# A change to a kernel

A Trainium2 kernel in Tile. Each change is traced through the code before it is run; then its result is given, and at the end why.

## The inputs

From the reference program:

~~~python
D_MODEL = 1024
BATCH = 1
SEQ = 128
DEPTH = 2
DEC_BATCH = 1
DEC_SEQ = 256
PAST_LEN = 128
GRID_W = 64
HEAD_DIM = 64
BRANCH_W = D_MODEL // 2
GLA_HEADS = 4
GLA_DV = BRANCH_W // GLA_HEADS
GLA_DK = GLA_DV // 2
GLA_LOWRANK = 16
GLA_TAU = 16.0
GLA_CHUNK = 32
SWA_Q_HEADS = BRANCH_W // HEAD_DIM
SWA_KV_HEADS = 2
SWA_GROUP = SWA_Q_HEADS // SWA_KV_HEADS
SWA_WINDOW = 128
SWA_BLOCK = 128
NA_HEADS = BRANCH_W // HEAD_DIM
NA_ROWS = 8
NA_COLS = 16
MLP_HIDDEN = 4 * D_MODEL
ROPE_BASE = 10000.0
EPS = 1e-6
Q_BLOCK = 128
SPLIT_SIZES = (
    GLA_HEADS * GLA_DK, GLA_HEADS * GLA_DK, GLA_HEADS * GLA_DV, GLA_HEADS * GLA_DV,
    GLA_LOWRANK, GLA_LOWRANK,
    SWA_Q_HEADS * HEAD_DIM, SWA_KV_HEADS * HEAD_DIM, SWA_KV_HEADS * HEAD_DIM,
    NA_HEADS * HEAD_DIM, NA_HEADS * HEAD_DIM, NA_HEADS * HEAD_DIM,
    D_MODEL, D_MODEL, D_MODEL,
)
IN_W = sum(SPLIT_SIZES)
kernel_name = "hybrid_prefix_diffusion_trunk_step"
~~~

The reference program's inputs, by name, type and shape:

~~~text
x_prompt: float32 [1, 128, 1024]
x_sample: float32 [1, 256, 1024]
state_gla: float32 [1, 2, 2, 4, 64, 128]
cache_swa_k: float32 [1, 2, 128, 2, 64]
cache_swa_v: float32 [1, 2, 128, 2, 64]
cache_na_k: float32 [1, 2, 128, 8, 64]
cache_na_v: float32 [1, 2, 128, 8, 64]
c: float32 [1, 1024]
c_ctx: float32 [1024]
w_mod: float32 [2, 1024, 6144]
b_mod: float32 [2, 6144]
norm1: float32 [2, 1024]
norm2: float32 [2, 1024]
w_in: float32 [2, 1024, 6944]
w_a2_f: float32 [2, 16, 256]
b_a_f: float32 [2, 256]
w_a2_b: float32 [2, 16, 256]
b_a_b: float32 [2, 256]
gla_onorm: float32 [2, 128]
qn_swa: float32 [2, 64]
kn_swa: float32 [2, 64]
sink_swa: float32 [2, 8]
qn_na: float32 [2, 64]
kn_na: float32 [2, 64]
rpb_na: float32 [2, 8, 15, 31]
w_pa: float32 [2, 512, 1024]
w_pb: float32 [2, 512, 1024]
w_pc: float32 [2, 512, 1024]
w_o: float32 [2, 1024, 1024]
w_fc1: float32 [2, 1024, 4096]
w_fc2: float32 [2, 4096, 1024]
~~~

## The kernel

This version passes the check below. Parts that the changes do not touch are left out, as marked.

~~~python
from contextlib import ExitStack
import numpy as np
import concourse.bass as bass
import concourse.tile as tile
from concourse import mybir
from concourse._compat import with_exitstack
F32 = mybir.dt.float32
F32R = mybir.dt.float32r
U8 = mybir.dt.uint8
I32 = mybir.dt.int32
AF = mybir.ActivationFunctionType
ALU = mybir.AluOpType
AX = mybir.AxisListType
D = 1024
KT = 8
T = 384
DEPTH = 2
HID = 4096
EPS = 1e-6
BIG = 1.0e30
LEVELS = (64, 32, 16, 8, 4, 2, 1)
OFF = dict(aq=0, ak=256, av=512, ar=1024, al=1536, bq=1568, bk=2080, bv=2208, cq=2336, ck=2848, cv=3360)
GOFF = dict(a=3872, b=4896, c=5920)
CONDS = ((0, slice(0, 128)), (1, slice(128, 384)))
_PAR = [("c", 16)]
# ... lines 26 to 28 left out
PAR = {}
_o = 0
for _n, _w in _PAR:
    PAR[_n] = slice(_o, _o + _w)
    _o += _w
NPAR = _o
@with_exitstack
def trunk_kernel(ctx: ExitStack, tc: tile.TileContext, A: dict):
    nc = tc.nc
    PSUM = bass.MemoryType.PSUM
    pers = ctx.enter_context(tc.tile_pool(name="pers", bufs=1))
    wpool = ctx.enter_context(tc.tile_pool(name="wpool", bufs=3))
    small = ctx.enter_context(tc.tile_pool(name="small", bufs=4))
    npool = ctx.enter_context(tc.tile_pool(name="npool", bufs=1))
    pmm = ctx.enter_context(tc.tile_pool(name="pmm", bufs=4, space=PSUM))
    pbx = ctx.enter_context(tc.tile_pool(name="pbx", bufs=3, space=PSUM))
    pmd = ctx.enter_context(tc.tile_pool(name="pmd", bufs=1, space=PSUM))
    dram = ctx.enter_context(tc.tile_pool(name="dram", bufs=1, space=bass.MemoryType.DRAM))
    def act(out, in_, func=AF.Copy, **kw):
        return nc.scalar.activation(out=out, in_=in_, func=func, **kw)
    def behind(later, earlier):
        tc.add_manual_dep(getattr(later, "ins", later), getattr(earlier, "ins", earlier).name,
                          mybir.DependencyInfo(mybir.DependencyClass.NoSync, mybir.DependencyReason.DATA), reason="issue order")
    def tt(out, a, b, op):
        nc.vector.tensor_tensor(out=out, in0=a, in1=b, op=op)
    def stt(out, a, s, b, op0, op1):
        nc.vector.scalar_tensor_tensor(out=out, in0=a, scalar=s, in1=b, op0=op0, op1=op1)
    def ts(out, a, s1, op0, s2=None, op1=None):
        if op1 is None:
            nc.vector.tensor_scalar(out, a, s1, None, op0=op0)
        else:
            nc.vector.tensor_scalar(out, a, s1, s2, op0=op0, op1=op1)
    def mm(out, lhsT, rhs, start=True, stop=True):
        nc.tensor.matmul(out, lhsT, rhs, start=start, stop=stop)
    def mid(ap, n):
        p, m = ap.shape
        return ap.rearrange("p (o m) -> p o m", o=1).to_broadcast([p, n, m])
    def last(ap, n):
        p, m = ap.shape
        return ap.rearrange("p (m o) -> p m o", o=1).to_broadcast([p, m, n])
    def load(name, shape, dt=F32):
        t = pers.tile(shape, dt, name=name)
        nc.sync.dma_start(out=t, in_=A[name])
        return t
    par = load("par", [128, NPAR])
    ident = load("ident", [128, 128])
    def P(n):
        return par[:, PAR[n]]
    xt = {}
    def alloc_x(ct):
        return pers.tile([128, T], F32, tag=f"x{ct}", name=f"x{ct}")
    xdram = dram.tile([D, T], F32, name="xdram")
    def load_x(ct, src):
        xt[ct] = alloc_x(ct)
        nc.sync.dma_start(out=xt[ct], in_=src[ct * 128:(ct + 1) * 128, :])
    ones = pers.tile([128, 256], F32, name="ones")
    nc.vector.memset(ones, 1.0)
    sT = pers.tile([128, KT, 32], F32, name="sT")
    nc.gpsimd.memset(sT, 0.0)
    th = small.tile([128, 16], F32, tag="s16", name="th")
    act(th, P("c"), AF.Tanh, scale=0.5)
    stt(th, th, 1.0, P("c"), ALU.add, ALU.mult)
    ts(sT[:, :, 0:2], th.rearrange("p (k c) -> p k c", c=2), 0.5, ALU.mult)
    consts = {}
    def late_consts():
        consts["swam"] = load("swam", [128, 2, T])
        for name, shape in (("lvl", [128, len(LEVELS) * 32]), ("colok", [128, 64])):
            r = wpool.tile([128, 1024], F32, tag="raw", name="mraw", bufs=NRAW)[:, :shape[1]]
            nc.sync.dma_start(out=r, in_=A[name])
            consts[name] = pers.tile(shape, U8, name=name)
            nc.vector.tensor_copy(consts[name], r)
        consts["lvl"] = consts["lvl"].rearrange("p (l t) -> p l t", t=32)
        consts["rope"] = load("rope", [128, 2, 2, 64])
        consts["tb"] = []
        for i in range(2):
            t_ = pers.tile([128, 640], F32, name=f"tb{i}")
            nc.gpsimd.memset(t_, 0.0)
            nc.gpsimd.memset(t_[:, 128:512], -BIG)
            consts["tb"].append(t_)
    def rstd(ss, n, inv):
        xe = small.tile([128, 32], F32, tag="rx", name="rx", bufs=2)[:, :n]
        y = small.tile([128, 32], F32, tag="ry", name="ry", bufs=2)[:, :n]
        t = small.tile([128, 32], F32, tag="rt", name="rt", bufs=2)[:, :n]
        ts(xe, ss, inv, ALU.mult, EPS, ALU.add)
        ts(y.bitcast(I32), xe.bitcast(I32), -0.5, ALU.mult, 1597463007.0, ALU.add)
        for _ in range(3):
            tt(t, y, y, ALU.mult)
            stt(t, t, -0.5, xe, ALU.mult, ALU.mult)
            stt(y, t, 1.5, y, ALU.add, ALU.mult)
        return y
    class Unit:
        alloc = None
        pre = None
        def __init__(self, srcs, comp, split=True, needs=()):
            self.srcs, self.comp, self.split, self.needs = srcs, comp, split, needs
        def load(self):
            if self.alloc:
                self.raw = self.alloc()
            else:
                self.raw = wpool.tile([128, 1024], F32, tag="raw", name="raw", bufs=NRAW)
            for dst, src in self.srcs:
                nc.sync.dma_start(out=dst(self.raw), in_=src)
        def cut(self):
            if not self.split:
                return
            self.hi = wpool.tile([128, 1024], F32R, tag="whi", name="whi", bufs=NHI)
            self.lo = wpool.tile([128, 1024], F32R, tag="wlo", name="wlo", bufs=NHI)
            n = self.n
            act(self.hi[:, :n], self.raw[:, :n])
            tt(self.lo[:, :n], self.raw[:, :n], self.hi[:, :n], ALU.subtract)
    units = []
    def add_unit(srcs, comp, n=1024, split=True, needs=()):
        u = Unit(srcs, comp, split, needs)
        u.n = n
        units.append(u)
    modcol = [pers.tile([128, 48, 2], F32, name=f"modcol{l}") for l in range(DEPTH)]
    a1 = [pers.tile([128, KT, 2], F32, name=f"a1_{l}") for l in range(DEPTH)]
    a2 = [pers.tile([128, KT, 2], F32, name=f"a2_{l}") for l in range(DEPTH)]
    g1 = [pers.tile([128, KT, 2], F32, name=f"g1_{l}") for l in range(DEPTH)]
    mdst = {}
    def mod_cols(l, acc, n, pt, dst, bias):
        for i in range(n):
            nc.tensor.transpose(pt[:, i, :], acc[:, i * 128:(i + 1) * 128], ident)
        v = pt.rearrange("p n (j r) -> p n r j", j=4)[:, :, 0:2, :]
        nc.vector.tensor_reduce(out=dst, in_=v, axis=AX.X, op=ALU.add)
        tt(dst, dst, last(bias, 2), ALU.add)
    def mod_done(l, cc):
        if cc in (3, 9):
            d, n = (a1, f"n1{l}") if cc == 3 else (a2, f"n2{l}")
            stt(d[l], modcol[l][:, 4 * cc - 4:4 * cc + 4, :], 1.0, last(P(n), 2), ALU.add, ALU.mult)
        if cc == 5:
            ts(g1[l], modcol[l][:, 16:24, :], 0.5, ALU.mult)
    def mod_pe(l, cc, acc_alloc, raw_alloc=None):
        w = A["w_mod"][l].rearrange("(k p) n -> p k n", p=128)
        out = []
        for u in range(4):
            def comp(un, u=u):
                if u == 0:
                    mdst["ps"] = pmd.tile([128, 512], F32, tag="md", name="md")
                ps = mdst["ps"]
                for i in range(2):
                    kt = 2 * u + i
                    j = kt % 4
                    mm(ps[32 * j:32 * j + 32, :], sT[:, kt, :], un.raw[:, i * 512:(i + 1) * 512], kt < 4, kt >= 4)
                if u == 3:
                    acc = acc_alloc()
                    act(acc, ps)
                    pc = pbx.tile([128, 4, 128], F32, tag="bx", name="pc")
                    c4 = slice(4 * cc, 4 * cc + 4)
                    mod_cols(l, acc, 4, pc, modcol[l][:, c4, :], P(f"bm{l}")[:, c4])
                    mod_done(l, cc)
            src = w[:, 2 * u:2 * u + 2, cc * 512:(cc + 1) * 512]
            un = Unit([(lambda r: r.rearrange("p (k n) -> p k n", k=2), src)], comp, split=False)
            un.n = 1024
            un.alloc = raw_alloc
            out.append(un)
        return out
    def mod_dve(l, cc, alloc, raw_alloc=None):
        w = A["w_mod"][l].rearrange("(k p) n -> p k n", p=128)
        out = []
        for u in range(4):
            def comp(un, u=u):
                if u == 0:
                    mdst["acc"] = [alloc(c) for c in range(2)]
                acc = mdst["acc"]
                for i in range(2):
                    kt = 2 * u + i
                    wv = un.raw[:, i * 512:(i + 1) * 512]
                    for c in range(2):
                        s_ = sT[:, kt, c:c + 1]
                        if kt == 0:
                            ts(acc[c], wv, s_, ALU.mult)
                        else:
                            stt(acc[c], wv, s_, acc[c], ALU.mult, ALU.add)
                if u == 3:
                    c4 = slice(4 * cc, 4 * cc + 4)
                    m = modcol[l][:, c4, :]
                    for c in range(2):
                        pc = pmd.tile([128, 4, 128], F32, tag="md", name="md")
                        for i in range(4):
                            nc.tensor.transpose(pc[:, i, :], acc[c][:, i * 128:(i + 1) * 128], ident)
                        nc.vector.tensor_reduce(out=m[:, :, c], in_=pc, axis=AX.X, op=ALU.add)
                    tt(m, m, last(P(f"bm{l}")[:, c4], 2), ALU.add)
                    mod_done(l, cc)
            src = w[:, 2 * u:2 * u + 2, cc * 512:(cc + 1) * 512]
            un = Unit([(lambda r: r.rearrange("p (k n) -> p k n", k=2), src)], comp, split=False)
            un.n = 1024
            un.alloc = raw_alloc
            out.append(un)
        return out
    def mod_first(kt, raws, acc_alloc):
        w = A["w_mod"][0].rearrange("(k p) n -> p k n", p=128)
        class U:
            needs, n, pre = (), 0, None
            def load(self):
                self.raw = []
                for s_ in range(2):
                    r = raws(s_)
                    nc.sync.dma_start(out=r, in_=w[:, :, s_ * D + kt * 128:s_ * D + kt * 128 + 128])
                    self.raw.append(r)
            def cut(self):
                pass
            def comp(self, _):
                ps = mdst["first"][:, 0:2, :]
                for s_ in range(2):
                    for k in range(KT):
                        j = k % 4
                        mm(ps[32 * j:32 * j + 32, s_, :], sT[:, k, :], self.raw[s_][:, k, :], k < 4, k >= 4)
                acc = acc_alloc()[:, 0:256]
                act(acc, ps.rearrange("p s n -> p (s n)"))
                pt = mdst["first"][:, 2:4, :]
                m = modcol[0][:, 0:16, :].rearrange("p (s k) c -> p k s c", s=2)[:, kt]
                mod_cols(0, acc, 2, pt, m, P("bm0")[:, 0:16].rearrange("p (s k) -> p k s", s=2)[:, kt])
                stt(a1[0][:, kt, :], m[:, 1, :], 1.0, P("n10")[:, kt:kt + 1].to_broadcast([128, 2]), ALU.add, ALU.mult)
        return U()
    nst = {}
    def norm_acc(ct):
        sq = npool.tile([128, T], F32, tag="nsq", name="nsq", bufs=2)
        act(sq, xt[ct], AF.Square)
        if ct == 0:
            nst["acc"] = npool.tile([128, T], F32, tag="nacc", name="nacc", bufs=1)
            nc.vector.tensor_copy(nst["acc"], sq)
        elif ct < KT - 1:
            tt(nst["acc"], nst["acc"], sq, ALU.add)
        if ct < KT - 2:
            return
        src = nst["acc"] if ct == KT - 2 else sq
        ps = pbx.tile([128, 4], F32, tag="bx", name="nss")
        for t in range(3):
            mm(ps[:, t:t + 1], src[:, t * 128:(t + 1) * 128], ones[:, 0:1])
        if ct == KT - 2:
            nst["ss"] = small.tile([128, 4], F32, tag="nss", name="nsum", bufs=1)
            ts(nst["ss"][:, 0:3], ps[:, 0:3], 1.0 / D, ALU.mult, EPS, ALU.add)
        else:
            nst["ps"] = ps
    hs = {}
    def norm_head():
        n = small.tile([128, 16], F32, tag="nch", name="nch", bufs=1)
        xe, y, xh, t = n[:, 0:3], n[:, 4:7], n[:, 8:11], n[:, 12:15]
        stt(xe, nst["ps"][:, 0:3], 1.0 / D, nst["ss"][:, 0:3], ALU.mult, ALU.add)
        ts(y.bitcast(I32), xe.bitcast(I32), -0.5, ALU.mult, 1597463007.0, ALU.add)
        ts(xh, xe, -0.5, ALU.mult)
        for _ in range(3):
            for c in range(3):
                c1 = slice(c, c + 1)
                stt(t[:, c1], y[:, c1], xh[:, c1], y[:, c1], ALU.mult, ALU.mult)
            stt(y, t, 1.5, y, ALU.add, ALU.mult)
        pr = pbx.tile([128, T], F32, tag="bx", name="nrs")
        for c in range(3):
            mm(pr[:, c * 128:(c + 1) * 128], y[:, c:c + 1].to_broadcast([128, 128]), ident)
        rs = npool.tile([128, T], F32, tag="nacc", name="nrb", bufs=1)
        act(rs, pr)
        nst["pr"], nst["rs"] = pr, rs
    def new_h():
        hs["hh"] = pers.tile([128, KT, T + 2], F32R, tag="hh", name="hh")
        hs["hl"] = pers.tile([128, KT, T + 2], F32R, tag="hl", name="hl")
    def scaled(ct, sc, sh):
        if ct == 0:
            new_h()
        hh, hl = hs["hh"], hs["hl"]
        for c, s_ in CONDS:
            act(hh[:, ct, s_], xt[ct][:, s_], AF.Copy, scale=sc[:, ct, c:c + 1])
            stt(hl[:, ct, s_], xt[ct][:, s_], sc[:, ct, c:c + 1], hh[:, ct, s_], ALU.mult, ALU.subtract)
        if ct == KT - 1:
            act(hh[:, :, T:], sh)
            tt(hl[:, :, T:], sh, hh[:, :, T:], ALU.subtract)
    def norm_kt(kt, sc, sh, halloc):
        hh, hl = hs["hh"][:, kt, :T], hs["hl"][:, kt, :T]
        u = npool.tile([128, T], F32, tag="nsq", name="nu", bufs=2)
        tt(u, xt[kt], nst["pr"] if kt == 0 else nst["rs"], ALU.mult)
        h = halloc()
        for c, s_ in CONDS:
            act(hh[:, s_], u[:, s_], AF.Identity, scale=sc[:, kt, c:c + 1], bias=sh[:, kt, c:c + 1])
            ts(h[:, s_], u[:, s_], sc[:, kt, c:c + 1], ALU.mult, sh[:, kt, c:c + 1], ALU.add)
        tt(hl, h, hh, ALU.subtract)
    tasks = []
    done = set()
    fronts = set()
    def spawn(name, gen, front=False):
        if front:
            k = 0
            while k < len(tasks) and tasks[k][0] in fronts:
                k += 1
            tasks.insert(k, (name, gen))
            fronts.add(name)
        else:
            tasks.append((name, gen))
    def step(width=None):
        for name, gen in tasks[:width or WIDTH]:
            try:
                next(gen)
            except StopIteration:
                tasks.remove((name, gen))
                done.add(name)
    def drain(names):
        n = 0
        while not all(x in done for x in names):
            step()
            n += 1
            assert n < 100000
    def run(us, rate):
        la_load, la_cut = LA
        n = len(us)
        for i in range(-la_load, n):
            if i + la_load < n:
                us[i + la_load].load()
            if 0 <= i + la_cut < n and i + la_cut >= 0:
                us[i + la_cut].cut()
            if i >= 0:
                u = us[i]
                if u.needs:
                    drain(u.needs)
                if u.pre:
                    u.pre()
                u.comp(u)
                for _ in range(int((i + 1) * rate) - int(i * rate)):
                    step()
    def feat_units(w, c0, nk, xin, evac, first_needs=(), nc_=2, n=T):
# ... lines 347 to 351 left out
        for u in range(nu):
            def comp(un, u=u):
                hh, hl = xin()
                for c in range(nc_):
                    if u == 0:
                        stt_[c] = pmm.tile([128, n], F32, tag="mm", name="mmf")
                    ps = stt_[c]
                    for i in range(kk):
                        kt = kk * u + i
                        a = i * wid + c * 128
                        wh, wl = un.hi[:, a:a + 128], un.lo[:, a:a + 128]
                        mm(ps, wh, hh(kt), kt == 0, False)
                        mm(ps, wh, hl(kt), False, False)
                        mm(ps, wl, hh(kt), False, kt == nk - 1)
                    if u == nu - 1:
                        evac(c, ps)
# ... lines 368 to 373 left out
    def tok_units(l, pieces, evac):
# ... lines 375 to 378 left out
        for u in range(4):
            def comp(un, u=u):
                for t in range(3):
                    if u == 0:
                        stt_[t] = pmm.tile([128, 512], F32, tag="mm", name="mmt")
                    ps = stt_[t][:, :wid]
                    for i in range(2):
                        kt = 2 * u + i
                        a = hs["hh"][:, kt, t * 128:(t + 1) * 128]
                        b = hs["hl"][:, kt, t * 128:(t + 1) * 128]
                        wh, wl = un.hi[:, i * wid:(i + 1) * wid], un.lo[:, i * wid:(i + 1) * wid]
                        mm(ps, a, wh, kt == 0, False)
                        mm(ps, a, wl, False, False)
                        mm(ps, b, wh, False, kt == KT - 1)
                    if u == 3:
                        evac(t, ps)
# ... lines 395 to 404 left out
    def h_in():
        hh, hl = hs["hh"], hs["hl"]
        return (lambda k: hh[:, k, :T]), (lambda k: hl[:, k, :T])
    def z_in():
        hh, hl = hs["hh"], hs["hl"]
        return (lambda k: hh[:, k, :]), (lambda k: hl[:, k, :])
    def x_update(l, ct, ps, gate):
        for c, s in CONDS:
            stt(xt[ct][:, s], ps[:, s], gate[:, ct, c:c + 1], xt[ct][:, s], ALU.mult, ALU.add)
    def mixer(l, mp):
        M = {}
        us = []
        def mt(shape, tag, bufs, name, dt=F32):
            return mp.tile(shape, dt, tag=tag, name=name, bufs=bufs)
        def t2(name, n=512):
            return mt([128, 512], "t2", 4, name)[:, :n]
        def t3(name):
            return mt([128, 770], "t3", 6, name)
        def w25(name):
            return mt([128, 640], "w25", 4, name)
        def bx(shape, name):
            return pbx.tile(shape, F32, tag="bx", name=name)
# ... lines 427 to 440 left out
        def new_oT(m):
            M["oTh" + m] = mt([128, 4, T], "oTh", 2, "oTh", F32R)
            M["oTl" + m] = mt([128, 4, T], "oTl", 2, "oTl", F32R)
# ... lines 444 to 473 left out
        def b_norm():
            ss = small.tile([128, 32], F32, tag="ss", name="ss", bufs=2)
# ... lines 476 to 520 left out
        def c_norm(zs, isk):
            ss = small.tile([128, 32], F32, tag="ss", name="ss", bufs=2)
# ... lines 523 to 546 left out
        def attn_prompt(m):
# ... lines 548 to 554 left out
            for half, ps in enumerate(pss):
                r = slice(64 * half, 64 * half + 64)
                mx = small.tile([128, 8], F32, tag="mx", name="mx")
# ... lines 558 to 564 left out
                dn = small.tile([128, 8], F32, tag="dn", name="dn")
# ... lines 566 to 587 left out
        def attn_pair(m, j):
# ... lines 589 to 606 left out
            mxs = [small.tile([128, 4], F32, tag="mx2", name="mx2") for _ in range(2)]
# ... lines 608 to 618 left out
            for half, (r, h, sc, mx) in enumerate(zip(rows, heads, scs, mxs)):
                dn = small.tile([128, 2], F32, tag="dn2", name="dn2")
# ... lines 621 to 629 left out
                for t in range(2):
                    ts(sc[:, t, 0:T], sc[:, t, 0:T], dn[:, t:t + 1], ALU.mult)
                yield
                pT = t3("pT")[:, :768].rearrange("p (c q) -> p c q", c=3)
                for t in range(2):
                    pp = bx([128, 3, 128], "pp")
                    for c in range(3):
                        s = c if (m == "B" or t == 0) else (c + 2) % 3
                        nc.tensor.transpose(pp[:, s, :], sc[:, t, c * 128:(c + 1) * 128], ident)
                    act(pT[:, :, t * 128:(t + 1) * 128], pp)
                pv.append((r, 64 * half if m == "B" else 64 * h, pT))
                yield
            po = bx([128, 256], "po")
            for c in range(3):
                for r, o, pT in pv:
                    mm(po[r, :], M["v" + m][:, 1 + c, o:o + 64], pT[:, c, :], c == 0, c == 2)
            act(M["oTh" + m][:, j, 128:T], po)
            tt(M["oTl" + m][:, j, 128:T], po, M["oTh" + m][:, j, 128:T], ALU.subtract)
            yield
        def gla_pre():
            ps = bx([32, T], "pal")
            for t in range(3):
                nc.tensor.transpose(ps[:, t * 128:(t + 1) * 128], M["al"][:, t, :], ident)
            alT = t2("alT", T)[0:32, :]
            act(alT, ps)
            yield
            wa2 = t2("wa2")[0:32, :]
            nc.sync.dma_start(out=wa2, in_=A["wa2"][l])
            FP = mt([128, 2, 2, T], "qTB", 1, "FP")
            e = []
            for d in range(2):
                e.append(t3("e")[:, :768].rearrange("p (a t) -> p a t", a=2))
                for p in range(2):
                    ps = bx([128, T], "pz")
                    i = 2 * d + p
                    mm(ps, wa2[:, i * 128:(i + 1) * 128], alT)
                    b = P(f"ba{l}")[:, i:i + 1]
                    act(e[d][:, p, :], ps, AF.Abs, bias=b)
                    ts(FP[:, d, p, :], ps, b, ALU.add, 0.0, ALU.min)
                    yield
            ex = [act(e[d], e[d], AF.Exp, scale=-1.0) for d in range(2)]
            ln = [act(e[d], e[d], AF.Ln, bias=1.0) for d in range(2)]
            behind(ln[0], ex[1])
            yield
            tot = mt([128, 2], "tot", 1, "tot")
            for d in range(2):
                tt(e[d], FP[:, d], e[d], ALU.subtract)
                for p in range(2):
                    L = e[d][:, p, :]
                    F = FP[:, d, p, :]
                    for c0, n in ((0, 128), (128, 256)):
                        if d == 0:
                            nc.vector.tensor_tensor_scan(F[:, c0:c0 + n], ones[:, 0:n], L[:, c0:c0 + n], 0.0, op0=ALU.mult, op1=ALU.add)
                        else:
                            nc.vector.memset(F[:, c0:c0 + 1], 0.0)
                            nc.vector.tensor_tensor_scan(F[:, c0 + 1:c0 + n], ones[:, 0:n - 1], L[:, c0:c0 + n - 1], 0.0, op0=ALU.mult, op1=ALU.add)
                    if d == 1:
                        tt(tot[:, p:p + 1], F[:, T - 1:T], L[:, T - 1:T], ALU.add)
                yield
            M["FP"], M["tot"] = FP, tot
        def gla_main():
            qa, ka = M["aqk"][:, 0:2, :], M["aqk"][:, 2:4, :]
            FP = M["FP"]
# ... lines 693 to 700 left out
            As = [As5[:, i] for i in range(3)]
            def products(Q, K, t, put, c0=0, s=None):
                s = t if s is None else s
                ps = [bx([128, 2, 128], "pA") for _ in range(2)]
                for g in range(2):
                    for hp in range(2):
                        r = slice(64 * hp, 64 * hp + 64)
                        mm(ps[hp][:, g, :], K[r, g, s * 128 - c0:s * 128 - c0 + 128], Q[r, g, t * 128 - c0:t * 128 - c0 + 128])
                for hp in range(2):
                    put(hp, ps[hp])
            Ac = [mt([128, 6, 32], f"Ac{hp}", 1, "Ac") for hp in range(2)]
            def blocks(Q, K, w, x):
                ps = [bx([128, 6, w], "pA") for _ in range(2)]
                for i in range(6):
                    for hp in range(2):
                        r = slice(64 * hp, 64 * hp + 64)
                        for k in range(128 // w):
                            s0, t0 = (i // 2 * 128 + w * k_ for k_ in (k, k ^ x))
                            mm(ps[hp][w * k:w * k + w, i, :], K[r, i % 2, s0:s0 + w], Q[r, i % 2, t0:t0 + w])
                return ps
            def place(src, w, x, put):
                for hp in range(2):
                    for k in range(128 // w):
                        r, c = slice(w * k, w * k + w), w * (k ^ x)
                        put(As5[r, 0:3, hp, :, c:c + w], src[hp][r].rearrange("p (t g) w -> p t g w", g=2))
            for hp, ps in enumerate(blocks(qa, ka, 32, 0)):
                act(Ac[hp], ps, AF.Copy, scale=2.0)
            yield
            def decay(b):
                E = []
                nb = 768 // (2 * b)
                for d in range(2):
                    v = FP[:, d, :, :].rearrange("p a (n w) -> p (a n) w", w=2 * b)
                    ref = v[:, :, b - 1 + d:b + d].to_broadcast([128, nb, 2 * b])
                    dv = t3("dd")[:, :768].rearrange("p (n w) -> p n w", w=2 * b)
                    tt(dv, v, ref, ALU.subtract)
                    act(dv[:, :, 0:b], dv[:, :, 0:b], AF.Exp, scale=-1.0 / 16)
                    act(dv[:, :, b:], dv[:, :, b:], AF.Exp, scale=1.0 / 16)
                    E.append(dv)
                return E
            E = decay(LEVELS[0])
            yield
            for li, b in enumerate(LEVELS):
                Q, K = t3("Q")[:, :768], t3("K")[:, :768]
# ... lines 745 to 752 left out
                if li + 1 < len(LEVELS):
                    E = decay(LEVELS[li + 1])
# ... lines 755 to 763 left out
            E = []
# ... lines 765 to 772 left out
            Q, K = (t3("Q")[:, :512].rearrange("p (a t) -> p a t", a=2) for _ in range(2))
# ... lines 774 to 785 left out
            QS = []
            for d in range(2):
# ... lines 788 to 790 left out
                else:
                    tb_ = small.tile([128, 2], F32, tag="tots", name="tots")
# ... lines 793 to 798 left out
            KS = t3("ks")[:, :512].rearrange("p (d a t) -> p d a t", d=2, a=2)
            fb = small.tile([128, 2], F32, tag="tots", name="fb")
# ... lines 801 to 826 left out
            for t in range(3):
# ... lines 828 to 839 left out
                ss = small.tile([128, 32], F32, tag="ss", name="ss", bufs=2)
# ... lines 841 to 854 left out
        def after(names, gen):
            while not all(n in done for n in names):
                yield
            yield from gen
        N = lambda s: f"{s}.{l}"
# ... lines 860 to 862 left out
            nc.vector.tensor_copy(M["vB"][:, t, :], ps[:, 160:288])
# ... lines 864 to 872 left out
        def ev_cq(t, ps):
            if t == 0:
                drain([N(f"bn{i}") for i in range(3)])
            cqk[t] = w25("cq")[:, :512]
            act(cqk[t], ps)
            if t == 2:
                spawn(N("cq"), c_norm(dict(cqk), False), front=FRONT)
        def ev_ck(t, ps):
            if t == 0:
                drain([N(f"cq{i}") for i in range(3)])
            cqk[t] = w25("ck")[:, :512]
            nc.vector.tensor_copy(cqk[t], ps)
            if t == 2:
                spawn(N("ck"), c_norm(dict(cqk), True), front=FRONT)
        def ev_cv(t, ps):
            act(M["vC"][:, t, :], ps)
            if t == 0:
                nc.gpsimd.dma_start(out=A["o_na_v"][l], in_=M["vC"][:, 0, :])
            if t == 2:
                new_oT("C")
                spawn(N("aCp"), after([N("ck0")], attn_prompt("C")))
                for j in range(4):
                    spawn(N(f"aC{j}"), after([N(f"ck{i}") for i in range(3)], attn_pair("C", j)))
                spawn(N("gpre"), after([N("aBp")] + [N(f"aB{j}") for j in range(4)], gla_pre()))
        M["sr"] = {}
        def ev_ar(t, ps):
            s = t2("srt")
            act(s, ps, AF.Tanh, scale=0.5)
            M["sr"][t] = w25("sr")[:, :512]
            stt(M["sr"][t], s, 1.0, ps, ALU.add, ALU.mult)
        def ev_aqk(i, ps):
            if i == 0:
                M["aqk"] = mt([128, 4, T], "aqk", 1, "aqk")
            act(M["aqk"][:, i, :], ps, AF.Copy, scale=0.125 if i < 2 else 1.0)
        if l == 0:
            fps = {}
            for kt in range(KT):
                def comp(un, kt=kt):
                    if kt == 0:
                        for c in range(4):
                            fps[c] = pmm.tile([128, T], F32, tag="mm", name="mmf")
                        for t in range(3):
                            fps[4 + t] = bx([128, 512], "mmt")
                    hh, hl = hs["hh"][:, kt, :T], hs["hl"][:, kt, :T]
                    for c in range(4):
                        wh, wl = un.hi[:, c * 128:(c + 1) * 128], un.lo[:, c * 128:(c + 1) * 128]
                        mm(fps[c], wh, hh, kt == 0, False)
                        mm(fps[c], wl, hh, False, False)
                        mm(fps[c], wh, hl, False, kt == KT - 1)
                        if kt == KT - 1:
                            ev_aqk(c, fps[c])
                    for t in range(3):
                        c = slice(t * 128, (t + 1) * 128)
                        ps = fps[4 + t]
                        wh, wl = un.hi[:, 512:1024], un.lo[:, 512:1024]
                        mm(ps, hh[:, c], wh, kt == 0, False)
                        mm(ps, hh[:, c], wl, False, False)
                        mm(ps, hl[:, c], wh, False, kt == KT - 1)
                        if kt == KT - 1:
                            qk[t] = w25("qk")
                            (act if t != 1 else nc.vector.tensor_copy)(qk[t][:, 0:512], ps)
# ... lines 934 to 939 left out
        else:
            def ev_aqk_z(i, ps):
                if i == 0:
                    M["aqk"] = mt([128, 4, T], "aqk", 1, "aqk")
                o = M["aqk"][:, i, :]
                sw = small.tile([128, 2], F32, tag="sw", name="sw")
                nc.vector.tensor_copy(sw, ps[:, T:])
                tt(o, ps[:, :T], nst["rs"], ALU.mult)
                for c, s_ in CONDS:
                    ts(o[:, s_], o[:, s_], sw[:, c:c + 1], ALU.add, 0.125 if i < 2 else 1.0, ALU.mult)
            def ev_bq(t, ps):
                qk[t] = w25("qk")
                (act if t != 1 else nc.vector.tensor_copy)(qk[t][:, 0:512], ps)
# ... lines 953 to 955 left out
                def pre(u=u):
                    for kt in (2 * u, 2 * u + 1):
                        norm_kt(kt, a1[l], modcol[l][:, 0:8, :], lambda: t3("nh")[:, :T])
# ... lines 959 to 964 left out
        def ev_av(t, ps):
            act(M["vA"][:, t, :], ps)
        us += tok_units(l, [(OFF["av"], 512)], ev_av)
        def ev_ar2(t, ps):
            ev_ar(t, ps)
            if t == 2:
                spawn(N("gmain"), after([N("gpre"), N("aCp")] + [N(f"aC{j}") for j in range(4)], gla_main()))
# ... lines 972 to 976 left out
        def o_in(m):
            def f():
                hh, hl = M["oTh" + m.upper()], M["oTl" + m.upper()]
                return (lambda k: hh[:, k, :]), (lambda k: hl[:, k, :])
            return f
        def ev_gate(cp):
            def f(c, ps):
                thr[2 * cp + c] = mt([128, T], "thr", 2, "thr")
                act(thr[2 * cp + c], ps, AF.Tanh, scale=0.5)
            return f
# ... lines 987 to 1014 left out
        def m_in():
            def g(i):
                return lambda k: mh["lo" if k < 4 else "hi"][i][:, k % 4, :]
            return g(0), g(1)
        def ev_o(cp):
            def f(c, ps):
                ct = 2 * cp + c
                x_update(l, ct, ps, g1[l])
                norm_acc(ct)
                scaled(ct, a2[l], modcol[l][:, 24:32, :])
            return f
# ... lines 1026 to 1028 left out
    def mlp(l, fp):
        h2 = {}
        us = []
        def ev1(hp):
            def f(c, ps):
                if not h2:
                    h2["h"] = fp.tile([128, 32, T], F32R, tag="h2h", name="h2h", bufs=1)
                    h2["l"] = fp.tile([128, 32, T], F32R, tag="h2l", name="h2l", bufs=1)
                i = 2 * hp + c
                r = fp.tile([128, T], F32, tag="rl", name="rl", bufs=2)
                sw = small.tile([128, 2], F32, tag="sw", name="sw")
                nc.vector.tensor_copy(sw, ps[:, T:])
                tt(r, ps[:, :T], nst["rs"], ALU.mult)
                for c_, s_ in CONDS:
                    act(r[:, s_], r[:, s_], AF.Relu, bias=sw[:, c_:c_ + 1])
                act(r, r, AF.Square)
                act(h2["h"][:, i, :], r)
                tt(h2["l"][:, i, :], r, h2["h"][:, i, :], ALU.subtract)
            return f
        def h2_in():
            return (lambda k: h2["h"][:, k, :]), (lambda k: h2["l"][:, k, :])
        def ev2(cp):
            def f(c, ps):
                ct = 2 * cp + c
                x_update(l, ct, ps, modcol[l][:, 40:48, :])
                if l == DEPTH - 1:
                    (nc.gpsimd if ct < KT - 2 else nc.scalar).dma_start(out=A["o_y"][ct * 128:(ct + 1) * 128, :], in_=xt[ct])
                else:
                    nc.gpsimd.dma_start(out=xdram[ct * 128:(ct + 1) * 128, :], in_=xt[ct])
                    norm_acc(ct)
                    scaled(ct, a1[l + 1], modcol[l + 1][:, 0:8, :])
            return f
        us += feat_units(A["w_fc1"][l], 0, KT, z_in, ev1(0), nc_=4, n=T + 2)
        us[0].pre = norm_head
        for hp in range(2, 16):
            us += feat_units(A["w_fc1"][l], hp * 256, KT, z_in, ev1(hp), n=T + 2)
        for cp in range(4):
            us += feat_units(A["w_fc2"][l], cp * 256, 32, h2_in, ev2(cp))
        return us
    def weave(us, extra, start, every):
        out = []
        extra = list(extra)
        n = 0
        for i, u in enumerate(us):
            out.append(u)
            while extra and i >= start + n * every:
                out.append(extra.pop(0))
                n += 1
        return out + extra
    import contextlib
    sched = tc.manual_schedule() if MANUAL else contextlib.nullcontext()
    with sched:
        for l in range(DEPTH):
            with tc.tile_pool(name=f"mix{l}", bufs=1) as mp:
                def mods(l_, ccs, dve=False):
                    def alloc(i=None):
                        if dve:
                            return mp.tile([128, 512], F32, tag=("vB", "kTB")[i], name="macc", bufs=1)
                        return mp.tile([128, 512], F32, tag="t2", name="macc", bufs=4)
                    return [u for cc in ccs for u in (mod_dve if dve else mod_pe)(l_, cc, alloc)]
                us = mixer(l, mp)
                if l == 0:
                    n = [0]
                    def raws(s_):
                        tag, b_, w_ = (("oTh", 2, 1536), ("oTl", 2, 1536), ("kTC", 1, 2560), ("vC", 1, 2048))[(0, 1, 0, 1, 2, 3)[n[0] % 6]]
                        n[0] += 1
                        return mp.tile([128, w_], F32, tag=tag, name="mraw", bufs=b_)[:, :1024].rearrange("p (k n) -> p k n", k=KT)
                    def acc():
                        return mp.tile([128, 512], F32, tag="t2", name="macc", bufs=4)
                    first = us[:KT]
                    us = us[KT:]
                    mod = [mod_first(kt, raws, acc) for kt in range(KT)]
                    for ct in range(KT):
                        load_x(ct, A["x"])
                    mod[0].load()
                    mod[0].load = lambda: None
                    for ct in range(KT):
                        norm_acc(ct)
# ... lines 1107 to 1110 left out
                    def start():
                        norm_head()
                        new_h()
                        pre0()
                        late_consts()
                    first[0].pre = start
                    mdst["first"] = pmd.tile([128, 4, 128], F32, tag="md", name="md")
                    run(mix, 0)
                    us = weave(us, mods(0, range(MD, MA), True), MOD2, MODE2)
                    us = weave(us, mods(0, range(4, MD)), MOD0, MODE0)
                else:
                    norm_head()
                    us = weave(us, mods(1, range(MB, MC), True), MOD1, MODE1)
                run(us, RATE)
            with tc.tile_pool(name=f"mlp{l}", bufs=1) as fp:
                us = mlp(l, fp)
                ex = []
                for l_, cc in [(0, i) for i in range(MA, 12)] + [(1, i) for i in (2, 3, 0, 1, 4, 5, 6, 7, 8, 9, 10, 11)[:MB]] if l == 0 else [(1, i) for i in range(MC, 12)]:
                    ex += mod_dve(l_, cc, lambda i: fp.tile([128, 512], F32, tag=f"macc{i}", name="macc", bufs=1),
                                  lambda: fp.tile([128, 1024], F32, tag="mraw", name="mraw", bufs=2))
                us = weave(us, ex, MODS, MODM)
                run(us, 0)
MANUAL = False
RATE, WIDTH, FRONT = 1.3, 3, False
MF = 1
MD, MA, MB, MC = 7, 10, 6, 10
MOD0, MODE0, MOD1, MODE1, MOD2, MODE2, MODS, MODM = 6, 2.5, 30, 2, 28, 2.4, 2, 2
LA = 6, 3
NRAW = 3
NHI = 3
def _consts():
    f = np.float32
    i = np.arange(128)
    swam = np.zeros((128, 2, 384), f)
    swam[:, 0, 128:256] = np.where(i[None, :] <= i[:, None], 0, -BIG)
    swam[:, 1, 0:128] = np.where(i[None, :] >= i[:, None], 0, -BIG)
    lvl = np.zeros((128, len(LEVELS), 32), f)
    j = i[:32]
    for k, b in enumerate(LEVELS):
        lvl[:, k, :] = (i[:, None] % 32 // (2 * b) == j[None, :] // (2 * b)) & (i[:, None] // b % 2 != j[None, :] // b % 2)
    cq = i % 64
    cs = np.clip(cq - 8, 0, 48)
    ck = np.arange(64)
    colok = ((ck[None, :] >= cs[:, None]) & (ck[None, :] < cs[:, None] + 16)).astype(f)
    n = np.arange(256)
    inv = (f(10000.0) ** (-np.arange(16, dtype=f) / f(16))).astype(f)
    ar = (n // 64).astype(f)[:, None] * inv[None, :]
    ac = (n % 64).astype(f)[:, None] * inv[None, :]
    cos = np.concatenate([np.cos(ar), np.cos(ar), np.cos(ac), np.cos(ac)], 1)
    sin = np.concatenate([-np.sin(ar), np.sin(ar), -np.sin(ac), np.sin(ac)], 1)
    rope = np.stack([cos, sin]).reshape(2, 2, 128, 64).transpose(2, 0, 1, 3).astype(f)
    return dict(ident=np.eye(128, dtype=f), swam=swam, lvl=lvl.reshape(128, -1), colok=colok, rope=rope)
def _layout(inputs):
    f = np.float32
    g = {k: np.asarray(v) for k, v in inputs.items()}
    out = _consts()
    out["x"] = np.concatenate([g["x_prompt"][0], g["x_sample"][0]], 0).T
    par = np.zeros((128, NPAR), f)
    def col(v):
        return v.reshape(-1, 128).T
    par[:, PAR["c"]] = np.stack([col(g["c_ctx"]), col(g["c"][0])], -1).reshape(128, 16)
    wa2 = np.zeros((DEPTH, 32, 512), f)
    for l in range(DEPTH):
        par[:, PAR[f"n1{l}"]] = col(g["norm1"][l])
        par[:, PAR[f"n2{l}"]] = col(g["norm2"][l])
        par[:, PAR[f"ba{l}"]] = np.concatenate([col(g["b_a_f"][l]), col(g["b_a_b"][l])], 1)
        par[:, PAR[f"bm{l}"]] = col(g["b_mod"][l])
        par[:, PAR[f"on{l}"]] = g["gla_onorm"][l][:, None]
        par[:, PAR[f"qc{l}"]] = np.tile(g["qn_na"][l], 2)[:, None]
        par[:, PAR[f"kc{l}"]] = np.tile(g["kn_na"][l], 2)[:, None]
        par[:, PAR[f"sink{l}"]] = g["sink_swa"][l][None, :]
        par[:, PAR[f"qs{l}"]] = g["qn_swa"][l][None, :]
        par[:, PAR[f"ks{l}"]] = g["kn_swa"][l][None, :]
        par[:, PAR[f"kr{l}"]] = g["kn_na"][l][None, :]
        wa2[l, 0:16, 0:256] = g["w_a2_f"][l]
        wa2[l, 16:32, 256:512] = g["w_a2_b"][l]
    out["par"] = par
    out["wa2"] = wa2
    out["rpb"] = np.broadcast_to(g["rpb_na"].reshape(DEPTH, 1, 3720), (DEPTH, 64, 3720))
    for k in ("state_gla", "cache_swa_k", "cache_swa_v", "cache_na_k", "cache_na_v", "w_mod", "w_in",
              "w_pa", "w_pb", "w_pc", "w_o", "w_fc1", "w_fc2"):
        out[k] = g[k]
    return {k: np.ascontiguousarray(v) for k, v in out.items()}
_OUTS = dict(o_y=(D, T), o_state=(DEPTH, 2, 4, 64, 128), o_swa_k=(DEPTH, 128, 128), o_swa_v=(DEPTH, 128, 128),
             o_na_k=(DEPTH, 128, 512), o_na_v=(DEPTH, 128, 512))
def _results(r):
    y = r["o_y"].T
    return (np.ascontiguousarray(y[None, :128]), np.ascontiguousarray(y[None, 128:]),
            r["o_state"][None],
            r["o_swa_k"].reshape(1, DEPTH, 128, 2, 64), r["o_swa_v"].reshape(1, DEPTH, 128, 2, 64),
            r["o_na_k"].reshape(1, DEPTH, 128, 8, 64), r["o_na_v"].reshape(1, DEPTH, 128, 8, 64))
def kernel(**inputs):
    import concourse.bacc as _bacc
    import concourse.tile as _tile
    from concourse import mybir as _mybir
    from concourse.bass_utils import run_bass_kernel_spmd as _run
    nc = _bacc.Bacc("TRN2", target_bir_lowering=False, num_devices=1)
    arrays, aps = {}, {}
    for k, a in _layout(inputs).items():
        arrays[f"in_{k}_dram"] = a
        aps[k] = nc.dram_tensor(f"in_{k}_dram", a.shape, _mybir.dt.from_np(a.dtype), kind="ExternalInput").ap()
    for k, s in _OUTS.items():
        aps[k] = nc.dram_tensor(f"out_{k}_dram", s, F32, kind="ExternalOutput").ap()
# ... lines 1214 to 1218 left out
~~~

## The check

Each version is built for the chip and then run in the instruction-level simulator with its race detector on. The run must end, and the outputs must be finite and agree with the reference within bounds. A version can fail by a data race, a semaphore race, a deadlock, NaN or inf, wrong values, a read of memory that it has not written, or a refusal by the build. The simulator fills memory that was never written with NaN and refuses most reads of bytes that still belong to an earlier tile. Tile gives a tile its slot at its first write; tiles of one tag take their slots in the order in which the code first writes them, while other ready work may be reordered; a deadlock over slots is found when the kernel is built.

## Change 1, to the kernel above

~~~diff
--- before.py
+++ after.py
@@ -81,10 +81,11 @@
     def load_x(ct, src):
         xt[ct] = alloc_x(ct)
         nc.sync.dma_start(out=xt[ct], in_=src[ct * 128:(ct + 1) * 128, :])
-    ones = pers.tile([128, 256], F32, name="ones")
+    ones = pers.tile([128, 1], F32, name="ones")
     nc.vector.memset(ones, 1.0)
     sT = pers.tile([128, KT, 32], F32, name="sT")
     nc.gpsimd.memset(sT, 0.0)
+    fold = load("fold", [128, 32])
     th = small.tile([128, 16], F32, tag="s16", name="th")
     act(th, P("c"), AF.Tanh, scale=0.5)
     stt(th, th, 1.0, P("c"), ALU.add, ALU.mult)
@@ -158,32 +159,7 @@
             stt(d[l], modcol[l][:, 4 * cc - 4:4 * cc + 4, :], 1.0, last(P(n), 2), ALU.add, ALU.mult)
         if cc == 5:
             ts(g1[l], modcol[l][:, 16:24, :], 0.5, ALU.mult)
-    def mod_pe(l, cc, acc_alloc, raw_alloc=None):
-        w = A["w_mod"][l].rearrange("(k p) n -> p k n", p=128)
-        out = []
-        for u in range(4):
-            def comp(un, u=u):
-                if u == 0:
-                    mdst["ps"] = pmd.tile([128, 512], F32, tag="md", name="md")
-                ps = mdst["ps"]
-                for i in range(2):
-                    kt = 2 * u + i
-                    j = kt % 4
-                    mm(ps[32 * j:32 * j + 32, :], sT[:, kt, :], un.raw[:, i * 512:(i + 1) * 512], kt < 4, kt >= 4)
-                if u == 3:
-                    acc = acc_alloc()
-                    act(acc, ps)
-                    pc = pbx.tile([128, 4, 128], F32, tag="bx", name="pc")
-                    c4 = slice(4 * cc, 4 * cc + 4)
-                    mod_cols(l, acc, 4, pc, modcol[l][:, c4, :], P(f"bm{l}")[:, c4])
-                    mod_done(l, cc)
-            src = w[:, 2 * u:2 * u + 2, cc * 512:(cc + 1) * 512]
-            un = Unit([(lambda r: r.rearrange("p (k n) -> p k n", k=2), src)], comp, split=False)
-            un.n = 1024
-            un.alloc = raw_alloc
-            out.append(un)
-        return out
-    def mod_dve(l, cc, alloc, raw_alloc=None):
+    def mod_units(l, cc, alloc, tmp, raw_alloc=None):
         w = A["w_mod"][l].rearrange("(k p) n -> p k n", p=128)
         out = []
         for u in range(4):
@@ -191,24 +167,28 @@
                 if u == 0:
                     mdst["acc"] = [alloc(c) for c in range(2)]
                 acc = mdst["acc"]
-                for i in range(2):
-                    kt = 2 * u + i
-                    wv = un.raw[:, i * 512:(i + 1) * 512]
-                    for c in range(2):
+                for c, e in enumerate((nc.vector, nc.gpsimd)):
+                    for i in range(2):
+                        kt = 2 * u + i
+                        wv = un.raw[:, i * 512:(i + 1) * 512]
                         s_ = sT[:, kt, c:c + 1]
                         if kt == 0:
-                            ts(acc[c], wv, s_, ALU.mult)
+                            e.tensor_scalar(acc[c], wv, s_, None, op0=ALU.mult)
                         else:
-                            stt(acc[c], wv, s_, acc[c], ALU.mult, ALU.add)
+                            e.scalar_tensor_tensor(out=acc[c], in0=wv, scalar=s_, in1=acc[c], op0=ALU.mult, op1=ALU.add)
                 if u == 3:
+                    part = small.tile([128, 32], F32, tag="part", name="part", bufs=2)
+                    for c in range(2):
+                        tr = tmp()
+                        nc.vector.transpose(tr, acc[c])
+                        nc.vector.tensor_reduce(out=part[:, 16 * c:16 * c + 16], in_=tr.rearrange("p (b j) -> p b j", j=32),
+                                                axis=AX.X, op=ALU.add)
+                    pv = part.rearrange("p (c q a) -> p a q c", c=2, a=4)
+                    ps = pmd.tile([128, 4, 2], F32, tag="md", name="md")
+                    for a in range(4):
+                        mm(ps[32 * a:32 * a + 32], fold, pv[:, a])
                     c4 = slice(4 * cc, 4 * cc + 4)
-                    m = modcol[l][:, c4, :]
-                    for c in range(2):
-                        pc = pmd.tile([128, 4, 128], F32, tag="md", name="md")
-                        for i in range(4):
-                            nc.tensor.transpose(pc[:, i, :], acc[c][:, i * 128:(i + 1) * 128], ident)
-                        nc.vector.tensor_reduce(out=m[:, :, c], in_=pc, axis=AX.X, op=ALU.add)
-                    tt(m, m, last(P(f"bm{l}")[:, c4], 2), ALU.add)
+                    tt(modcol[l][:, c4, :], ps, last(P(f"bm{l}")[:, c4], 2), ALU.add)
                     mod_done(l, cc)
             src = w[:, 2 * u:2 * u + 2, cc * 512:(cc + 1) * 512]
             un = Unit([(lambda r: r.rearrange("p (k n) -> p k n", k=2), src)], comp, split=False)
@@ -255,7 +235,7 @@
         src = nst["acc"] if ct == KT - 2 else sq
         ps = pbx.tile([128, 4], F32, tag="bx", name="nss")
         for t in range(3):
-            mm(ps[:, t:t + 1], src[:, t * 128:(t + 1) * 128], ones[:, 0:1])
+            mm(ps[:, t:t + 1], src[:, t * 128:(t + 1) * 128], ones)
         if ct == KT - 2:
             nst["ss"] = small.tile([128, 4], F32, tag="nss", name="nsum", bufs=1)
             ts(nst["ss"][:, 0:3], ps[:, 0:3], 1.0 / D, ALU.mult, EPS, ALU.add)
@@ -679,10 +659,10 @@
                     F = FP[:, d, p, :]
                     for c0, n in ((0, 128), (128, 256)):
                         if d == 0:
-                            nc.vector.tensor_tensor_scan(F[:, c0:c0 + n], ones[:, 0:n], L[:, c0:c0 + n], 0.0, op0=ALU.mult, op1=ALU.add)
+                            nc.vector.tensor_tensor_scan(F[:, c0:c0 + n], ones.to_broadcast([128, n]), L[:, c0:c0 + n], 0.0, op0=ALU.mult, op1=ALU.add)
                         else:
                             nc.vector.memset(F[:, c0:c0 + 1], 0.0)
-                            nc.vector.tensor_tensor_scan(F[:, c0 + 1:c0 + n], ones[:, 0:n - 1], L[:, c0:c0 + n - 1], 0.0, op0=ALU.mult, op1=ALU.add)
+                            nc.vector.tensor_tensor_scan(F[:, c0 + 1:c0 + n], ones.to_broadcast([128, n - 1]), L[:, c0:c0 + n - 1], 0.0, op0=ALU.mult, op1=ALU.add)
                     if d == 1:
                         tt(tot[:, p:p + 1], F[:, T - 1:T], L[:, T - 1:T], ALU.add)
                 yield
@@ -1080,12 +1060,12 @@
     with sched:
         for l in range(DEPTH):
             with tc.tile_pool(name=f"mix{l}", bufs=1) as mp:
-                def mods(l_, ccs, dve=False):
-                    def alloc(i=None):
-                        if dve:
-                            return mp.tile([128, 512], F32, tag=("vB", "kTB")[i], name="macc", bufs=1)
-                        return mp.tile([128, 512], F32, tag="t2", name="macc", bufs=4)
-                    return [u for cc in ccs for u in (mod_dve if dve else mod_pe)(l_, cc, alloc)]
+                def mods(l_, ccs):
+                    def acc(c):
+                        return npool.tile([128, 512], F32, tag="nsq", name="macc", bufs=2)
+                    def tmp():
+                        return mp.tile([128, 512], F32, tag="t2", name="mtr", bufs=4)
+                    return [u for cc in ccs for u in mod_units(l_, cc, acc, tmp)]
                 us = mixer(l, mp)
                 if l == 0:
                     n = [0]
@@ -1116,31 +1096,32 @@
                     first[0].pre = start
                     mdst["first"] = pmd.tile([128, 4, 128], F32, tag="md", name="md")
                     run(mix, 0)
-                    us = weave(us, mods(0, range(MD, MA), True), MOD2, MODE2)
-                    us = weave(us, mods(0, range(4, MD)), MOD0, MODE0)
+                    us = weave(us, mods(0, range(4, MA)), MOD0, MODE0)
                 else:
                     norm_head()
-                    us = weave(us, mods(1, range(MB, MC), True), MOD1, MODE1)
+                    us = weave(us, mods(1, range(MB, MC)), MOD1, MODE1)
                 run(us, RATE)
             with tc.tile_pool(name=f"mlp{l}", bufs=1) as fp:
                 us = mlp(l, fp)
                 ex = []
                 for l_, cc in [(0, i) for i in range(MA, 12)] + [(1, i) for i in (2, 3, 0, 1, 4, 5, 6, 7, 8, 9, 10, 11)[:MB]] if l == 0 else [(1, i) for i in range(MC, 12)]:
-                    ex += mod_dve(l_, cc, lambda i: fp.tile([128, 512], F32, tag=f"macc{i}", name="macc", bufs=1),
-                                  lambda: fp.tile([128, 1024], F32, tag="mraw", name="mraw", bufs=2))
+                    ex += mod_units(l_, cc, lambda i: fp.tile([128, 512], F32, tag=f"macc{i}", name="macc", bufs=1),
+                                    lambda: npool.tile([128, 512], F32, tag="nsq", name="mtr", bufs=2),
+                                    lambda: fp.tile([128, 1024], F32, tag="mraw", name="mraw", bufs=2))
                 us = weave(us, ex, MODS, MODM)
                 run(us, 0)
 MANUAL = False
 RATE, WIDTH, FRONT = 1.3, 3, False
 MF = 1
-MD, MA, MB, MC = 7, 10, 6, 10
-MOD0, MODE0, MOD1, MODE1, MOD2, MODE2, MODS, MODM = 6, 2.5, 30, 2, 28, 2.4, 2, 2
+MA, MB, MC = 10, 6, 10
+MOD0, MODE0, MOD1, MODE1, MODS, MODM = 5, 2.1, 30, 2, 2, 2
 LA = 6, 3
 NRAW = 3
 NHI = 3
 def _consts():
     f = np.float32
     i = np.arange(128)
+    fold = (i[:, None] % 32 == i[None, :32]).astype(f)
     swam = np.zeros((128, 2, 384), f)
     swam[:, 0, 128:256] = np.where(i[None, :] <= i[:, None], 0, -BIG)
     swam[:, 1, 0:128] = np.where(i[None, :] >= i[:, None], 0, -BIG)
@@ -1159,7 +1140,7 @@
     cos = np.concatenate([np.cos(ar), np.cos(ar), np.cos(ac), np.cos(ac)], 1)
     sin = np.concatenate([-np.sin(ar), np.sin(ar), -np.sin(ac), np.sin(ac)], 1)
     rope = np.stack([cos, sin]).reshape(2, 2, 128, 64).transpose(2, 0, 1, 3).astype(f)
-    return dict(ident=np.eye(128, dtype=f), swam=swam, lvl=lvl.reshape(128, -1), colok=colok, rope=rope)
+    return dict(ident=np.eye(128, dtype=f), fold=fold, swam=swam, lvl=lvl.reshape(128, -1), colok=colok, rope=rope)
 def _layout(inputs):
     f = np.float32
     g = {k: np.asarray(v) for k, v in inputs.items()}
~~~

### Trace

**Step 1. The hunks in order.**
- `ones` shrinks from [128,256] to [128,1]; a load `fold` [128,32] is added in `pers`.
- `mod_pe` goes. `mod_dve` becomes `mod_units`: the c=0 accumulator on `nc.vector`, the c=1 accumulator on `nc.gpsimd`; the end becomes a vector transpose, a reduce into `part` (`small`, bufs 2), four matmuls into `md` PSUM, and one add.
- `norm_acc` passes `ones` whole.
- Both scans read `ones.to_broadcast`.
- `mods`: accumulators in `npool` tag `nsq` (bufs 2), transposes in `t2` (bufs 4).
- Weave constants change; MLP transposes use `nsq`.
- `_consts` gains `fold`.

**Step 2. Does `fold` exist when read?** `_consts` returns it, `_layout` starts with `out = _consts()`, and `kernel` makes an AP for every layout item. Shape: `i[:, None] % 32 == i[None, :32]` is [128,32], cast to fp32. `load("fold", [128, 32])` writes it before any matmul. Closed.

**Step 3. `ones`.** The memset fills one column. `norm_acc` needs rhs [128,1] and gets it. The scans see n = 128, 256, then 127, 255, all with step 0 and value 1.0, the former values. The scan output is F, so the broadcast is only a source. All the printed readers were converted; uses in omitted lines cannot be seen.

**Step 4. The accumulation.** The loop order is now c outer, i inner. At u=0: kt=0 writes acc[c] by `tensor_scalar`, then kt=1 adds. At u=1: kt 2,3. At u=3: kt 6,7. Each accumulator is written in full (512 columns) before `in1=acc[c]` reads it. Vector and GpSimd share only sources: `un.raw` and `sT`. Their outputs are two different tiles, so concurrent execution has no shared write. The in-place chain on GpSimd touches the same partitions on the same cores, and Tile also tracks its RAW. The raw slot is released after all accessors, GpSimd included. All GpSimd operands are SBUF fp32 with a [P,1] scalar, and PSUM is not touched. The Trainium skill describes GpSimd elementwise work but does not name the fused two-operation form there, so some build risk remains.

**Step 5. Is the transpose algebra right?** The vector transpose works on 32×32 blocks: tr[32a+i, 32b+j] = acc[32a+j, 32b+i]. Reducing j gives part[32a+i, 16c+b], the sum over quadrant a of column 32b+i. With b = 0..15 and c = 0,1 all 32 columns of `part` are written. For cc's column 128q+32a'+m the block is b = 4q+a', so the free index is 16c+4q+a'. The rearrangement `(c q a)` with c=2, a=4 gives q=4 and exactly that index. `pv[:, a]` is [128,4,2]. `fold` sums rows 32a+m over the four quadrants, so ps[32a'+m, q, c] is the complete sum for that column. First trip: a'=0, m=0, q=0 gives column 0. Middle: a'=2, m=5, q=1 is b=6, column 197 = 128+69. Last: a'=3, m=31, q=3 gives b=15, column 511. These match `modcol[p, 4cc+q, c]`.

**Step 6. PSUM.** Each matmul has K=128, M=32, N=8 and output starts 0, 32, 64, 96. `start=True` clears has_written bits over the bank and the written quadrant only, so the four do not disturb each other; no partial sum is kept open anyway. All 128 partitions × 8 values are written before the add reads them. The add has one PSUM tensor input, `ps`; the bias is SBUF. `md` has one buffer: `mdst["first"]` finishes in `run(mix, 0)`, before any `mod_units` comp. The removed `mod_pe` held `md` over four units; the new use lasts only for the end of u==3. No cycle there.

**Step 7. Are modulation columns ready before their readers?** `ev_o` reads `g1`, `a2` and `modcol[24:32]`, needing cc 4 to 9. Formerly the last of the 12 units for 7..9 came at 28+11·2.4 = 54.4, after base unit 55. Now 24 units start at 5, the last at 5+23·2.1 = 53.3, after base unit 54. cc 5's last (n=7) is at 19.7. Nothing becomes later than the former last. Layer 1 keeps 30 and 2 with 16 units, and the MLP lists are equal in count and order. This closes the unwritten-read question.

**Step 8. Can `nsq` deadlock?** The two accumulators fill both slots from u=0 to u=3. The other users are `norm_kt` (`u`) and `norm_acc` (`sq`). A `sq` caught in between would wait for the u==3 transposes. Do those need `sq`? They need raw loads, whose slots free through cuts and matmuls; matmul banks `mm` free through `x_update`, which writes `xt[ct]` and not `sq`. A later `x_update` uses another ct. There is no arc back. In the MLP, `mtr` is transposed into and reduced at once, with accumulators in their own tags. The next group's accumulators wait for the previous transposes, which precede them. Acyclic.

**Step 9. `t2`.** `mtr` is written and read in adjacent instructions, once per c. Printed holders across a yield are `alT` and `wa2`, two of four slots; `srt` is brief. A cycle would need all four slots held, by one generator or by several together. Omitted lines hold other `t2` users, which cannot be excluded. The old `macc` interleaved in the same way, but over a narrower stretch.

**Step 10. Space, in the MLP phase.** h2 98304, hh/hl 24704, x 12288, wpool 36864, rl+macc+mraw 15360, swam/lvl/colok/rope/tb/ident/sT/modcol/a,g tiles about 12320, par about 2232, small about 1776, nacc 1536, nsq 3072, ones 1024: about 209480 of about 212,800 bytes. New: nsq +1024, fold +128, part +256, ones −1020 gives +388, about 209868, and padding of small tiles adds a few hundred. It fits. The mixer total cannot be formed; its pool gains no tag, and the persistent growth is the same.

**Step 11. Removed names.** `MD`, `MOD2`, `MODE2`, `mod_pe` and `mod_dve` have no printed use left; `mod_cols` still serves `mod_first`. The inner `acc(c)` is local to `mods`, apart from the later `acc()`.

**Step 12. Weighing.** No fault follows from the printed lines. The riskiest new access is the quadrant-wise fold through `pv[:, a]`, closed by `rearrange("p (c q a) -> p a q c", c=2, a=4)`. What remains is the build's acceptance of the GpSimd fused operation, the unseen mixer space, and slot pressure on `t2`. The forecast is a pass.

Verdict before the run: it passes the check (chance of passing: 79 in 100).

### Result

The version was refused by the build.

~~~text
ValueError: I-984: Engine Pool is invalid for TensorScalarPtr instruction. Must be DVE. A scalar_tensor_tensor runs only on the Vector engine (DVE), and the compiler refuses the program. Use nc.vector.scalar_tensor_tensor
  line 1196, in kernel: trunk_kernel(tc, aps)
  line 1103, in trunk_kernel: run(us, RATE)
  line 323, in run: u.comp(u)
  line 178, in comp: e.scalar_tensor_tensor(out=acc[c], in0=wv, scalar=s_, in1=acc[c], op0=ALU.mult, op1=ALU.add)
~~~

## Trying a fix

I-984 rejects Pool for the TensorScalarPtr form issued at line 178 in `comp`, the `e.scalar_tensor_tensor(...)` call. Steps 4 and 12 left this operation open as a build risk. The change loops over `(nc.vector, nc.gpsimd)`: c=0 passes on Vector, then c=1, i=0, kt=0 issues `e.tensor_scalar` without refusal, and kt=1 brings the fused call on Pool. The repair must supply multiplication and addition separately for c=1. Moving that accumulator to Vector would discard the intended engine split. A scaled copy needs no new tile: both Vector reads of `un.raw` come first in code order, and no later accumulator reads that half. Scaling `wv` in place and adding it therefore suffices. `mods` and the MLP both reach this one call; no other printed fused call uses GpSimd.

~~~diff
--- before.py
+++ after.py
@@ -175,6 +175,9 @@
                         if kt == 0:
                             e.tensor_scalar(acc[c], wv, s_, None, op0=ALU.mult)
+                        elif c == 0:
+                            stt(acc[c], wv, s_, acc[c], ALU.mult, ALU.add)
                         else:
-                            e.scalar_tensor_tensor(out=acc[c], in0=wv, scalar=s_, in1=acc[c], op0=ALU.mult, op1=ALU.add)
+                            e.tensor_scalar(wv, wv, s_, None, op0=ALU.mult)
+                            e.tensor_tensor(out=acc[c], in0=acc[c], in1=wv, op=ALU.add)
                 if u == 3:
                     part = small.tile([128, 32], F32, tag="part", name="part", bufs=2)
~~~

GpSimd now receives only `tensor_scalar`, already accepted at kt=0, and an elementwise add. The in-place write waits for the earlier Vector read of the same raw half, and every unit loads its own raw data, so values survive. No bytes or slots are added. The refusal may have hidden slot pressure on `nsq` or `t2`, mixer space, or trouble in the new transpose and broadcast scans; those remain the main doubts, but a pass is more likely. Chance of passing: 77 in 100.

The patched version passed the check.

The run confirms that the builder accepts `tensor_scalar` and `tensor_tensor` on GpSimd and that the whole program passes; it was not run on a chip. For the check the patch cures the fault. It keeps the c=1 accumulator on GpSimd but gives up the fused instruction there and, since `wv` is scaled in place for every `kt` but 0, the freedom of both engines to read such a half at once. Every printed caller reaches the mended lines.

## Why change 1 failed

The rule that decides the case comes from the builder's message: `scalar_tensor_tensor` belongs to the Vector engine alone, whatever operands it is given. No ordering, slot or value is involved. Before the change the helper `stt` protected these lines, because it always calls `nc.vector.scalar_tensor_tensor`.

On a chip. The build refuses this version, so no program exists and nothing reaches a chip.

The trace in hindsight. Step 4 went wrong. It reached the deciding call and wrote that "some build risk remains", yet it went on without settling legality. It took SBUF fp32 operands and a [P,1] scalar as enough, but operand legality does not show that the engine has the instruction. The printed code gave a warning: `stt` is tied to `nc.vector`, and every printed `nc.gpsimd` call before the change is a memset or a DMA.

Step 12 then ranked the fold through `pv[:, a]` as the riskiest access and put the unsettled instruction among the leftovers. The new engine for an old instruction should have led. The patched version leaves the fold, the broadcast scans and the slot use of the change as they were, and it passes.

Step 10 has a slip: its group of constants sums to 12192 bytes, not "about 12320". The totals are therefore 209352 before and 209740 after, still under about 212,800. Step 7's positions recount correctly.

To carry over. When a change moves an instruction to another engine, for instance through a loop variable such as `e`, check for each method called on it that the engine supports that instruction, apart from whether its operands are legal. On this builder `scalar_tensor_tensor` is Vector only, while an SBUF fp32 `tensor_scalar` multiplication with a [P,1] scalar and an SBUF fp32 `tensor_tensor` add, as used here, are accepted on GpSimd.
